# A change to a kernel

A Trainium2 kernel in Tile. Each change is traced through the code before it is run; then its result is given, and at the end why.

## The inputs

From the reference program:

~~~python
D_MODEL = 2048
BATCH = 1
SEQ = 256
DEPTH = 2
CHUNK = 64
Q_BLOCK = 128
D_MIX = D_MODEL
D_POOL = D_MIX // 2
D_DIFF = D_MIX - D_POOL
POOL_WINDOWS = (2, 4, 8, 16)
N_POOL_GROUPS = len(POOL_WINDOWS)
POOL_GROUP_DIM = D_POOL // N_POOL_GROUPS
DIFF_HEADS = 8
DIFF_V_DIM = D_DIFF // DIFF_HEADS
DIFF_QK_DIM = DIFF_V_DIM // 2
D_QK = DIFF_HEADS * 2 * DIFF_QK_DIM
D_IN = 2 * D_POOL + 2 * D_QK + 2 * D_DIFF
ROPE_THETA = 10000.0
EPS = 1e-6
NEG_INF = -1e30
kernel_name = "hybrid_pool_diffattn_sandwich_adaln"
_drawn_inputs = setup_inputs
def setup_inputs(seed: int = 0) -> dict:
    key = jax.random.key(seed)
    ks = jax.random.split(key, 20)
    f32 = jnp.float32
    nrm = lambda k, shape, s: jax.random.normal(k, shape, f32) * s
    x = jax.random.normal(ks[0], (BATCH, SEQ, D_MODEL), f32)
    c = jax.random.normal(ks[1], (BATCH, D_MODEL), f32)
    offset = jax.random.randint(ks[2], (BATCH, 1), 0, 8192, dtype=jnp.int32)
    positions = offset + jnp.arange(SEQ, dtype=jnp.int32)[None, :]
    return {
        "x": x,
        "c": c,
        "positions": positions,
        "w_ada": nrm(ks[3], (DEPTH, D_MODEL, 3 * D_MODEL), 0.1 * D_MODEL ** -0.5),
        "b_ada": nrm(ks[4], (DEPTH, 3 * D_MODEL), 0.01),
        "g_pre": 1.0 + nrm(ks[5], (DEPTH, D_MODEL), 0.02),
        "w_in": nrm(ks[6], (DEPTH, D_MODEL, D_IN), D_MODEL ** -0.5),
        "w_pool": nrm(ks[7], (DEPTH, N_POOL_GROUPS, POOL_GROUP_DIM, POOL_GROUP_DIM), POOL_GROUP_DIM ** -0.5),
        "pool_scale": 1.0 + nrm(ks[8], (DEPTH, D_POOL), 0.02),
        "lambda_q1": nrm(ks[9], (DEPTH, DIFF_QK_DIM), 0.1),
        "lambda_k1": nrm(ks[10], (DEPTH, DIFF_QK_DIM), 0.1),
        "lambda_q2": nrm(ks[11], (DEPTH, DIFF_QK_DIM), 0.1),
        "lambda_k2": nrm(ks[12], (DEPTH, DIFF_QK_DIM), 0.1),
        "subln_g": 1.0 + nrm(ks[13], (DEPTH, DIFF_V_DIM), 0.02),
        "w_out": nrm(ks[14], (DEPTH, D_MIX, D_MODEL), D_MIX ** -0.5),
        "g_post": 1.0 + nrm(ks[15], (DEPTH, D_MODEL), 0.02),
    }
def setup_inputs(seed=0):
    import zlib
    import numpy as np
    out = dict(_drawn_inputs(seed))
    spreads = {}
    factors = {'pool_scale': 3.661, 'lambda_q1': 3.883, 'subln_g': 3.893, 'g_post': 2.684}
    for name, (base, spread) in spreads.items():
        noise = np.random.default_rng([zlib.crc32(name.encode()), seed]).standard_normal(out[name].shape)
        drawn = base * np.exp(spread * noise) if base else spread * noise
        out[name] = __import__('jax').numpy.asarray(drawn.astype(out[name].dtype))
    for name, factor in factors.items():
        out[name] = (out[name] * factor).astype(out[name].dtype)
    return out
~~~

## The kernel

This version passes the check below.

~~~python
import math
from contextlib import ExitStack
import numpy as np
import concourse.bass as bass
import concourse.tile as tile
from concourse import mybir
from concourse._compat import with_exitstack
F32 = mybir.dt.float32
F32R = mybir.dt.float32r
BF16 = mybir.dt.bfloat16
I32 = mybir.dt.int32
AF = mybir.ActivationFunctionType
ALU = mybir.AluOpType
AX = mybir.AxisListType
PSUM = bass.MemoryType.PSUM
DEPTH = 2
S = 256
D = 2048
P = 128
NST = S // P
KT = D // P
NB = 512
H = 8
DQK = 64
HALF = 32
CHUNK = 64
WINDOWS = (2, 4, 8, 16)
EPS = 1e-6
NEG = -1e30
SCALE = 1.0 / math.sqrt(DQK)
LAM_INIT = [0.8 - 0.6 * math.exp(-0.3 * i) for i in range(DEPTH)]
INV_FREQ = (
    1.0, 0.7498942, 0.56234133, 0.4216965, 0.31622776, 0.23713736, 0.17782794, 0.13335215,
    0.1, 0.07498942, 0.056234129, 0.042169649, 0.031622775, 0.023713738, 0.017782794, 0.013335215,
    0.01, 0.0074989423, 0.0056234132, 0.0042169648, 0.0031622779, 0.0023713738, 0.0017782794, 0.0013335215,
    0.001, 0.00074989418, 0.00056234130, 0.00042169649, 0.00031622778, 0.00023713738, 0.00017782794, 0.00013335215,
)
U, GP, Q, K, V, GD = (0, 1), (2, 3), (4, 5), (6, 7), (8, 9), (10, 11)
def _pi_parts():
    hi, lo = 2 * math.pi, 2.4492935982947064e-16
    parts, rem = [], hi
    for _ in range(5):
        q = 2.0 ** (math.floor(math.log2(rem)) - 7)
        p = math.floor(rem / q) * q
        parts.append(p)
        rem -= p
    last = parts[:2] + [(hi - parts[0] - parts[1]) + lo]
    return parts, last
class Unit:
    def __init__(self, w, l, nb, k, first, last, more):
        self.w, self.l, self.nb, self.k = w, l, nb, k
        self.first, self.last, self.more = first, last, more
        self.extras = []
        self.group, self.far = 0, False
class Kern:
    def __init__(self, ctx, tc, a, out):
        self.tc, self.nc, self.a, self.out = tc, tc.nc, a, out
        pool = lambda name, bufs, **kw: ctx.enter_context(tc.tile_pool(name=name, bufs=bufs, **kw))
        self.cp = pool("cp", 1)
        self.sp = pool("sp", 2)
        self.zp = pool("zp", 12)
        self.hp = pool("hp", 9)
        self.rawp = pool("rawp", 4)
        self.wp = pool("wp", 3)
        self.adap = pool("adap", 3)
        self.tp = pool("tp", 4)
        self.pp = pool("pp", 2)
        self.accp = pool("accp", 4, space=PSUM)
        self.psp = pool("psp", 4, space=PSUM)
        self.dp = pool("dp", 2, space=bass.MemoryType.DRAM)
        self.names = 0
        self.live = 0
    def name(self, s):
        self.names += 1
        return f"{s}{self.names}"
    def t(self, pool, shape, tag, dt=F32, **kw):
        return pool.tile(shape, dt, tag=tag, name=self.name(tag), **kw)
    def ps(self):
        self.live += 1
        return self.t(self.psp, [P, 512], "ps")
    def setup(self):
        nc, a, cp = self.nc, self.a, self.cp
        c_row = [self.t(self.adap, [1, D // 2], "ada") for _ in range(2)]
        for i in range(2):
            nc.sync.dma_start(c_row[i], a["c"][:, i * D // 2 : (i + 1) * D // 2])
        self.pos_i = self.t(cp, [P, NST], "posi", I32)
        nc.sync.dma_start(self.pos_i, a["positions"])
        self.invf = self.t(cp, [P, HALF], "invf")
        nc.sync.dma_start(self.invf, a["invf"])
        self.cols = self.t(cp, [P, DEPTH, 80], "cols")
        nc.sync.dma_start(self.cols, a["cols"])
        self.ident = self.t(cp, [P, P], "ident")
        nc.sync.dma_start(self.ident, a["ident"])
        self.ones = self.t(cp, [1, P], "ones")
        nc.vector.memset(self.ones, 1.0)
        self.halfpi = self.t(cp, [P, 1], "halfpi")
        nc.vector.memset(self.halfpi, math.pi / 2)
        self.ind = self.t(cp, [1, P], "ind", BF16)
        nc.vector.memset(self.ind, 0.0)
        nc.vector.memset(self.ind[:, 0:CHUNK], 1.0)
        self.neg = self.t(cp, [1, CHUNK], "neg", BF16)
        nc.vector.memset(self.neg, NEG)
        self.sqj = self.t(cp, [P, NB], "sqj", BF16)
        self.load_x()
        self.cb = self.t(cp, [P, D], "cb")
        for j in range(4):
            b = self.ps()
            nc.tensor.matmul(b, self.ones, c_row[j // 2][0:1, (j % 2) * 512 : (j % 2 + 1) * 512], start=True, stop=True)
            nc.scalar.copy(self.cb[:, j * 512 : (j + 1) * 512], b)
            if j == 2:
                self.xss = self.t(self.sp, [P, NST, 4], "xss")
                for i in range(4):
                    self.square(0, i)
        self.live -= 4
        self.rope_angles()
        self.b1 = self.t(cp, [P, DEPTH, 32], "b1")
        nc.vector.tensor_scalar(self.b1, self.cols[:, :, 16:48], 1.0, None, op0=ALU.add)
        self.mod = [self.t(cp, [P, 2, 48], f"mod{l}") for l in range(DEPTH)]
        self.A = [self.t(cp, [P, KT], f"A{l}") for l in range(DEPTH)]
        self.B = [self.t(cp, [P, KT], f"B{l}") for l in range(DEPTH)]
    def load_x(self):
        self.x = [self.t(self.cp, [P, D], f"x{st}") for st in range(NST)]
        for st in range(NST):
            self.nc.sync.dma_start(self.x[st], self.a["x"][st * P : (st + 1) * P, :])
    def late_setup(self):
        nc, a, cp = self.nc, self.a, self.cp
        self.band = self.t(cp, [P, 4, 272], "band")
        nc.sync.dma_start(self.band, a["band"])
        lam = self.t(self.tp, [P, DEPTH, 4, DQK], "t2")
        nc.sync.dma_start(lam.rearrange("p l v d -> p (l v d)"), a["lam"].partition_broadcast(P))
        for _ in range(self.LAG):
            yield 0
        self.nlam = self.t(cp, [P, DEPTH], "nlam")
        prod = self.t(self.tp, [P, 2 * DEPTH, DQK], "t2")
        for l in range(DEPTH):
            for j in range(2):
                nc.vector.tensor_tensor(prod[:, 2 * l + j, :], lam[:, l, 2 * j, :], lam[:, l, 2 * j + 1, :], op=ALU.mult)
        dots = self.t(self.sp, [P, 2 * DEPTH], "lamdots")
        nc.vector.tensor_reduce(dots, prod, axis=AX.X, op=ALU.add)
        ex = self.t(self.sp, [P, DEPTH, 2], "lamexp")
        nc.scalar.activation(ex.rearrange("p l j -> p (l j)"), dots, AF.Exp)
        for l in range(DEPTH):
            nc.vector.scalar_tensor_tensor(
                self.nlam[:, l : l + 1], ex[:, l, 1:2], LAM_INIT[l], ex[:, l, 0:1], op0=ALU.subtract, op1=ALU.subtract
            )
    def rope_angles(self):
        nc, cp = self.nc, self.cp
        v = nc.vector
        W = NST * HALF
        ft, it = self.t(self.tp, [P, 5, W], "t2"), self.t(self.tp, [P, 2, W], "t2", I32)
        pos = self.t(cp, [P, NST], "posf")
        v.tensor_copy(pos, self.pos_i)
        ang, nf, nh, nl, mag = (ft[:, i, :] for i in range(5))
        ni, hi_i = it[:, 0, :], it[:, 1, :]
        for st in range(NST):
            v.tensor_scalar(ang[:, st * HALF : (st + 1) * HALF], self.invf, pos[:, st : st + 1], None, op0=ALU.mult)
        parts, last = _pi_parts()
        inv = 1.0 / (2 * math.pi)
        sh = 8192.0
        v.tensor_scalar(ni, ang, inv, None, op0=ALU.mult)
        v.tensor_copy(nf, ni)
        v.tensor_scalar(hi_i, nf, 1.0 / sh, None, op0=ALU.mult)
        v.tensor_copy(nh, hi_i)
        v.scalar_tensor_tensor(nl, nh, -sh, nf, op0=ALU.mult, op1=ALU.add)
        terms = [(41000.0 * sh * p, nh, sh * p) for p in parts] + [(sh / 2 * p, nl, p) for p in parts]
        terms.sort(key=lambda z: -z[0])
        for _, n, c in terms:
            v.scalar_tensor_tensor(ang, n, -c, ang, op0=ALU.mult, op1=ALU.add)
        v.tensor_scalar(ni, ang, inv, None, op0=ALU.mult)
        v.tensor_copy(nf, ni)
        for c in last:
            v.scalar_tensor_tensor(ang, nf, -c, ang, op0=ALU.mult, op1=ALU.add)
        v.scalar_tensor_tensor(mag, ang, -1.0, ang, op0=ALU.mult, op1=ALU.max)
        self.mag, self.ang = mag, ang
    def rope_sines(self):
        nc, cp = self.nc, self.cp
        mag, ang = self.mag, self.ang
        self.cos = [self.t(cp, [P, NST, HALF], f"cos{i}") for i in range(2)]
        self.sin = [self.t(cp, [P, NST, 2, HALF], f"sin{i}") for i in range(2)]
        cos, sin = self.cos[1], self.sin[1]
        nc.scalar.activation(cos.rearrange("p s d -> p (s d)"), mag, AF.Sin, bias=self.halfpi, scale=-1.0)
        a3 = ang.rearrange("p (s d) -> p s d", s=NST)
        nc.scalar.activation(sin[:, :, 1, :], a3, AF.Sin)
    def rope_tables(self):
        v, cos, sin = self.nc.vector, self.cos[1], self.sin[1]
        v.tensor_scalar(sin[:, :, 0, :], sin[:, :, 1, :], -1.0, None, op0=ALU.mult)
        v.tensor_scalar(self.cos[0], cos, SCALE, None, op0=ALU.mult)
        v.tensor_scalar(self.sin[0], sin, SCALE, None, op0=ALU.mult)
    def rsqrt(self, ss, n, mul, tag):
        gp = self.nc.gpsimd
        x, h = (self.t(self.sp, [P, n], tag + i) for i in "xh")
        yi = self.t(self.sp, [P, n], tag + "y", I32)
        y = yi.bitcast(F32)
        gp.tensor_scalar(x, ss, mul, EPS, op0=ALU.mult, op1=ALU.add)
        self.guess(yi, x)
        for _ in range(3):
            gp.tensor_tensor(h, y, y, op=ALU.mult)
            gp.tensor_tensor(h, h, x, op=ALU.mult)
            gp.tensor_scalar(h, h, -0.5, 1.5, op0=ALU.mult, op1=ALU.add)
            gp.tensor_tensor(y, y, h, op=ALU.mult)
        return y
    def guess(self, yi, x):
        v = self.nc.vector
        v.tensor_scalar(yi, x.bitcast(I32), 1, None, op0=ALU.logical_shift_right)
        v.tensor_scalar(yi, yi, -1, 0x5F3759DF, op0=ALU.mult, op1=ALU.add)
    def rms(self, parts, tag):
        v = self.nc.vector
        s1, x, u, h = (self.t(self.sp, [P, 1], tag + i) for i in "sxuh")
        yi = self.t(self.sp, [P, 1], tag + "y", I32)
        y = yi.bitcast(F32)
        v.tensor_reduce(s1, parts, axis=AX.X, op=ALU.add)
        yield y
        v.tensor_scalar(x, s1, 1.0 / D, EPS, op0=ALU.mult, op1=ALU.add)
        yield y
        v.tensor_scalar(yi, x.bitcast(I32), 1, None, op0=ALU.logical_shift_right)
        v.tensor_scalar(u, x, -0.5, None, op0=ALU.mult)
        yield y
        v.tensor_scalar(yi, yi, -1, 0x5F3759DF, op0=ALU.mult, op1=ALU.add)
        yield y
        for _ in range(3):
            v.scalar_tensor_tensor(h, y, u, y, op0=ALU.mult, op1=ALU.mult)
            yield y
            v.scalar_tensor_tensor(y, h, 1.5, y, op0=ALU.add, op1=ALU.mult)
            yield y
    def together(self, *gens):
        got, left = [None] * len(gens), list(range(len(gens)))
        while left:
            for i in list(left):
                try:
                    got[i] = next(gens[i])
                except StopIteration:
                    left.remove(i)
        return got
    def split(self, src, shape, hi_tag, lo_tag, pool):
        parts = [self.t(pool, shape, tag, F32R) for tag in (hi_tag, lo_tag)]
        self.split_into(*parts, src)
        return parts
    def split_into(self, hi, lo, src):
        self.nc.scalar.copy(hi, src)
        self.nc.vector.tensor_tensor(lo, src, hi.bitcast(F32), op=ALU.subtract)
    def ada_load(self, lead=False):
        if self.to_load:
            l, nt, i = self.to_load.pop(0)
            w = self.t(self.zp, [P, D // 2], "z") if lead else self.t(self.adap, [P, D // 2], "ada")
            self.nc.sync.dma_start(w, self.a["w_ada"][l, nt][:, i * D // 2 : (i + 1) * D // 2])
            self.loaded.append(w)
    def ada(self, l, nt, i, load=True):
        w = self.loaded.pop(0)
        self.nc.vector.scalar_tensor_tensor(
            w, w, 1.0, self.cb[:, i * D // 2 : (i + 1) * D // 2], op0=ALU.mult, op1=ALU.mult,
            accum_out=self.mod[l][:, i, nt : nt + 1],
        )
        if load:
            self.ada_load()
        if i and 16 <= nt < 32:
            self.ab(l, nt - 16)
            self.made[l] = nt - 15
            kp = (nt - 16) // 2
            if nt % 2 and l == self.l and kp not in self.begun:
                self.side.insert(0, self.begin_h(l, kp))
        if i and nt == 47:
            self.side.insert(0, self.gate(l))
    def ab(self, l, kt):
        v = self.nc.vector
        sl, m = slice(kt, kt + 1), self.mod[l]
        sc = slice(16 + kt, 17 + kt)
        v.scalar_tensor_tensor(self.A[l][:, sl], m[:, 0, sc], m[:, 1, sc], self.b1[:, l, sl], op0=ALU.add, op1=ALU.add)
        v.tensor_tensor(self.A[l][:, sl], self.A[l][:, sl], self.cols[:, l, 48 + kt : 49 + kt], op=ALU.mult)
        v.scalar_tensor_tensor(self.B[l][:, sl], m[:, 0, sl], m[:, 1, sl], self.cols[:, l, sl], op0=ALU.add, op1=ALU.add)
    def gate(self, l):
        nc = self.nc
        col = self.t(self.sp, [P, KT], "gcol")
        nc.vector.tensor_tensor(col, self.mod[l][:, 0, 32:48], self.mod[l][:, 1, 32:48], op=ALU.add)
        nc.vector.tensor_tensor(col, col, self.b1[:, l, 16:32], op=ALU.add)
        nc.vector.tensor_tensor(col, col, self.cols[:, l, 64:80], op=ALU.mult)
        yield 1
        b = self.ps()
        nc.tensor.transpose(b[0:KT, 0:P], col, self.ident)
        yield 0
        row = self.t(self.sp, [KT, P], "grow", bufs=1)
        nc.scalar.copy(row, b[0:KT, 0:P])
        self.live -= 1
        far = self.t(self.dp, [1, D], "gate")
        nc.sync.dma_start(far.rearrange("o (k p) -> (o k) p", p=P), row)
        while len(self.cat) < 4 or not self.pooled >= 4:
            yield 0
        self.G = self.t(self.cp, [P, D], "Gw")
        nc.sync.dma_start(self.G, far.partition_broadcast(P))
        self.G_made = True
    def square(self, st, j):
        self.nc.scalar.activation(
            self.sqj, self.x[st][:, j * 512 : (j + 1) * 512], AF.Square, accum_out=self.xss[:, st, j : j + 1]
        )
    def pre_norm(self):
        s1 = self.t(self.sp, [P, NST], "xs1")
        self.nc.vector.tensor_reduce(s1, self.xss, axis=AX.X, op=ALU.add)
        r = self.rsqrt(s1, NST, 1.0 / D, "xr")
        self.xr = [r[:, st : st + 1] for st in range(NST)]
    def begin_h(self, l, kp, lead=False):
        self.begun.add(kp)
        self.leading += lead
        return self.make_h(l, kp, lead)
    def make_h(self, l, kp, lead=False):
        nc = self.nc
        eng = nc.vector if lead else nc.gpsimd
        xn = self.t(self.tp, [P, NST, S], "t2")
        for st in range(NST):
            eng.tensor_scalar(xn[:, st, :], self.x[st][:, kp * S : (kp + 1) * S], self.xr[st], None, op0=ALU.mult)
        yield 1
        b = self.ps()
        for i in range(2):
            for st in range(NST):
                nc.tensor.transpose(b[:, i * S + st * P : i * S + (st + 1) * P], xn[:, st, i * P : (i + 1) * P], self.ident)
        yield 0
        while self.leading and not lead:
            yield 0
        hf = self.t(self.tp, [P, 2, S], "hf", bufs=2)
        parts = [self.t(self.hp, [P, 2, S], tag, F32R) for tag in ("hhi", "hlo")]
        for i in range(2):
            kt = 2 * kp + i
            while kt >= self.made[l]:
                yield 0
            nc.scalar.activation(
                hf[:, i, :], b[:, i * S : (i + 1) * S], AF.Identity,
                bias=self.B[l][:, kt : kt + 1], scale=self.A[l][:, kt : kt + 1],
            )
            if lead:
                hi, lo = (p[:, i, :] for p in parts)
                nc.scalar.copy(hi, hf[:, i, :])
                yield 0
                nc.vector.tensor_tensor(lo, hf[:, i, :], hi.bitcast(F32), op=ALU.subtract)
        self.live -= 1
        if lead:
            self.leading -= 1
        else:
            self.split_into(*parts, hf)
        self.h[kp] = parts
    def load(self, u):
        u.raw = self.t(self.rawp, [P, 2, NB], "raw")
        self.nc.sync.dma_start(u.raw, self.a[u.w][u.l, u.nb][:, u.k : u.k + 2, :])
    def mm(self, u, acc, sts=range(NST)):
        nc = self.nc
        hi, lo = u.parts
        kw = {"skip_group_check": True} if u.more else {}
        lh, ll = (self.h if u.w == "w_in" else self.cat)[u.k // 2]
        for i in range(2):
            order = [(st, p) for st in sts for p in ((lh, hi), (lh, lo), (ll, hi))]
            if u is self.units[0]:
                order = [(st, p) for p in ((lh, hi), (ll, hi), (lh, lo)) for st in sts]
            f = u.first and i == 0 and not u.more
            e = u.last and i == 1
            seen = {st: 0 for st in sts}
            for st, (a, b) in order:
                seen[st] += 1
                nc.tensor.matmul(
                    acc[st], a[:, i, st * P : (st + 1) * P], b[:, i, :], start=f and seen[st] == 1, stop=e and seen[st] == 3, **kw
                )
    def accs(self):
        return [self.t(self.accp, [P, NB], "acc") for _ in range(NST)]
    DEEP, RAW, ADA = 2, 4, 3
    BANKS = 4
    TURN = 1
    SHARE = True
    LATE, LAG = 40, 6
    START = [1, 2]
    RATE = {(0, 0): 0.92, (0, 1): 0.8, (1, 0): 0.8, (1, 1): 1.0}
    ORDER = [Q[0], GD[0], K[0], GD[1], Q[1], GP[0], K[1], GP[1], V[0], U[0], U[1], V[1]]
    def plan(self):
        extras = []
        for l in range(DEPTH):
            for kt in range(KT):
                extras += [(l, nt, i) for nt in (kt, 16 + kt) for i in range(2)]
            extras += [(l, 32 + nt, i) for nt in range(KT) for i in range(2)]
        self.to_load = list(extras)
        units = []
        lead = []
        credit = 0.0
        kp_at = [[None] * 8 for _ in range(DEPTH)]
        def take(to):
            e = extras.pop(0)
            to.append(e)
            if e[2] and 16 <= e[1] < 32 and e[1] % 2:
                kp_at[e[0]][(e[1] - 16) // 2] = len(units) + 3
        while kp_at[0][self.START[0] - 1] is None:
            take(lead)
        for i in range(8):
            if kp_at[0][i]:
                kp_at[0][i] = 0
        for l in range(DEPTH):
            done, ended, visits = [0] * 12, [], []
            if l:
                kp_at[l] = [None if t is None else 0 for t in kp_at[l]]
            while len(ended) < 12:
                for b in range(12):
                    if done[b] == 8:
                        continue
                    av = sum(1 for t in kp_at[l] if t is not None and t <= len(units))
                    if av <= done[b]:
                        while kp_at[l][done[b]] is None:
                            take(units[-1].extras)
                        av = done[b] + 1
                    for kp in range(done[b], av):
                        u = Unit("w_in", l, b, 2 * kp, kp == done[b], kp == av - 1, done[b] > 0)
                        u.end = av == 8
                        units.append(u)
                        credit += self.RATE[l, 0]
                        while credit >= 1 and extras:
                            take(u.extras)
                            credit -= 1
                    done[b] = av
                    if av == 8:
                        ended.append(b)
            block = dict(zip(ended, self.ORDER))
            for u in units:
                if u.w == "w_in" and u.l == l:
                    u.nb = block[u.nb]
            out = [(nb, 0, 4) for nb in range(4)] + [(nb, 4, 8) for nb in (2, 3, 0, 1)]
            for nb, k0, k1 in out:
                if nb == 2 and k0:
                    while extras and extras[0][0] == l:
                        take(units[-2].extras)
                for kp in range(k0, k1):
                    last = kp == k1 - 1 and (k1 == 8 or nb < 2)
                    u = Unit("w_out", l, nb, 2 * kp, kp == 0 or kp == k0 and nb < 2, last, nb < 2 and k0 > 0)
                    u.end = kp == 7
                    units.append(u)
                    credit += self.RATE[l, 1]
                    if k0 and nb == 1:
                        u.group, u.far = 2 * l + 1, True
                    while credit >= 1 and extras and not u.group:
                        take(u.extras)
                        credit -= 1
            while l + 1 < DEPTH and kp_at[l + 1][self.START[l + 1] - 1] is None:
                take(units[-9].extras)
        for l in range(1, DEPTH):
            i = next(i for i, u in enumerate(units) if u.l == l)
            for u in units[i : i + 4]:
                u.group = 2 * l
            for u in units[i + 3 : i + 4 + self.DEEP]:
                u.far = True
        return lead, units
    def run(self):
        lead, self.units = self.plan()
        self.loaded, self.side = [], []
        self.made, self.leading = [0] * DEPTH, 0
        self.at, self.needs, self.pairs, self.turning, self.pools = 0, {}, 0, False, False
        self.setup()
        self.begin_layer(0)
        for i in range(len(lead)):
            if i == len(lead) - 1:
                self.load(self.units[0])
            self.ada_load(True)
        for i in range(1, self.RAW):
            self.load(self.units[i])
            if i <= self.ADA:
                self.ada_load()
        for i, e in enumerate(lead):
            if i == 1:
                for j in range(4):
                    self.square(1, j)
                self.pre_norm()
                self.rope_sines()
            if i == 3:
                for kp in range(self.START[0]):
                    self.side.append(self.begin_h(0, kp, True))
            self.ada(*e, load=False)
            self.advance()
            if i == 4:
                self.rope_tables()
            if i == len(lead) - 2:
                self.nc.scalar.copy(*self.begin_split(0))
        self.end_split(0)
        while self.side:
            self.advance()
        for i in range(1, self.DEEP):
            self.split_unit(i)
        for l in range(DEPTH):
            self.layer(l)
    def split_unit(self, i):
        if i < len(self.units):
            self.nc.scalar.copy(*self.begin_split(i))
            self.end_split(i)
    def begin_split(self, i):
        u = self.units[i]
        where = [(self.zp, "z")] * 2 if u.far else [(self.wp, "whi"), (self.wp, "wlo")]
        u.parts = [self.t(pool, [P, 2, NB], tag, F32R) for pool, tag in where]
        return u.parts[0], u.raw
    def end_split(self, i):
        u = self.units[i]
        self.nc.vector.tensor_tensor(u.parts[1], u.raw, u.parts[0].bitcast(F32), op=ALU.subtract)
        if i + self.RAW < len(self.units):
            self.load(self.units[i + self.RAW])
    def advance(self):
        for g in list(self.side):
            if g not in self.needs:
                self.step(g)
            while g in self.needs and self.live + abs(self.needs[g]) <= self.BANKS:
                self.step(g)
                if self.needs.get(g, 0) >= 0:
                    break
    def step(self, g):
        try:
            self.needs[g] = next(g)
        except StopIteration:
            self.needs.pop(g, None)
            self.side.remove(g)
    def drain(self, cond):
        while not cond():
            self.advance()
    def slot(self):
        i = self.at
        u = self.units[i]
        self.start(i)
        nxt = self.units[i + 1] if i + 1 < len(self.units) else None
        if nxt and u.last and nxt.first and nxt.w == u.w and nxt.l == u.l and nxt.more:
            self.preload(i + 1)
        self.mm(u, self.acc[u.w, u.nb])
        self.at += 1
        self.over(u)
    def start(self, i):
        u = self.units[i]
        self.split_unit(i + self.DEEP)
        if self.after:
            self.after.pop(0)()
        if u.first and (u.w, u.nb) not in self.acc:
            self.preload(i)
    def over(self, u):
        if u.last:
            self.after.append(lambda: (self.end_visit if u.w == "w_in" else self.end_out)(u))
    def group(self):
        us = [u for u in self.units[self.at :] if u.group == self.units[self.at].group]
        for u in us:
            self.start(self.at)
            self.mm(u, self.acc[u.w, u.nb], [0])
            self.at += 1
        yield
        for u in us:
            self.mm(u, self.acc[u.w, u.nb], [1])
        yield us
    def beside(self, u):
        self.advance()
        for e in u.extras:
            self.ada(*e)
    def preload(self, i):
        u = self.units[i]
        self.acc[u.w, u.nb] = acc = self.accs()
        if u.more:
            z = self.z if u.w == "w_in" else self.y
            for st in range(NST):
                if st and u.last and self.SHARE:
                    self.nc.vector.tensor_copy(acc[st], z[u.nb][:, st, :])
                else:
                    self.nc.scalar.copy(acc[st], z[u.nb][:, st, :])
    def begin_layer(self, l):
        self.l = l
        self.h, self.begun = {}, set()
        self.load_small(l)
        self.done, self.turned, self.pooled = set(), set(), 0
        self.z, self.y, self.acc, self.after = {}, {}, {}, []
        self.cat = {}
        self.G_made = False
        self.n = 0
    def layer(self, l):
        while self.units[self.at].w == "w_in":
            u = self.units[self.at]
            self.drain(lambda: u.k // 2 in self.h)
            self.slot()
            self.beside(u)
            self.n += 1
            if self.n == self.LATE and l == 0:
                self.side.append(self.late_setup())
            if self.n == self.LATE + 8:
                self.side.append(self.load_pool_weights(l))
        while self.after:
            self.after.pop(0)()
        self.tail(l)
    def end_visit(self, u):
        nc, nb = self.nc, u.nb
        acc = self.acc.pop(("w_in", nb))
        if u.k // 2 == 0 or nb not in self.z:
            self.z[nb] = self.t(self.zp, [P, NST, NB], "z")
        z = self.z[nb]
        if u.end and nb in Q + K:
            self.rope(nb, acc)
        else:
            for st in range(NST):
                nc.scalar.activation(z[:, st, :], acc[st], AF.Silu if nb in GP + GD and u.end else AF.Copy)
        if u.end:
            self.done.add(nb)
            self.finished(u.l, nb)
    def load_small(self, l):
        nc = self.nc
        self.wps = self.t(self.cp, [P, 8, S], "Gw")
        self.subln = self.t(self.cp, [P, P], "subln")
    def load_pool_weights(self, l):
        nc = self.nc
        nc.sync.dma_start(self.subln, self.a["subln_g"][l : l + 1, :].partition_broadcast(P))
        nc.sync.dma_start(self.wps, self.a["w_pool"][l])
        wp = self.wps.rearrange("p (g c) d -> p g c d", g=4)
        pss = []
        for g in (0, 2):
            pss.append(self.t(self.tp, [P, 2, S], "t2"))
            nc.sync.dma_start(
                pss[-1].rearrange("p g d -> p (g d)"), self.a["pool_scale"][l : l + 1, g * S : (g + 2) * S].partition_broadcast(P)
            )
        for _ in range(self.LAG):
            yield 0
        nc.gpsimd.tensor_scalar(self.subln, self.subln, 1.0 - LAM_INIT[l], None, op0=ALU.mult)
        for g in (0, 2):
            for ct in range(2):
                w = wp[:, g : g + 2, ct, :]
                nc.gpsimd.tensor_tensor(w, w, pss[g // 2], op=ALU.mult)
            yield 0
    def finished(self, l, nb):
        if nb in GD:
            z = self.z[nb]
            for st in range(NST):
                zz = z[:, st, :].rearrange("p (h d) -> p h d", h=4)
                self.nc.gpsimd.tensor_tensor(zz, zz, self.subln.unsqueeze(1).to_broadcast([P, 4, P]), op=ALU.mult)
        for b in range(2):
            if nb in (U[b], GP[b]) and {U[b], GP[b]} <= self.done:
                self.side += [self.pool_group(l, 2 * b), self.pool_group(l, 2 * b + 1)]
            if nb in (Q[b], K[b], V[b], GD[b]) and {Q[b], K[b], V[b], GD[b]} <= self.done:
                self.side += [self.heads(l, 2 * b), self.heads(l, 2 * b + 1)]
    def rope(self, nb, acc):
        nc, v = self.nc, self.nc.vector
        z = self.z[nb]
        self.drain(lambda: not self.turning)
        self.turning = True
        rot = []
        cos, sin = (x[0 if nb in Q else 1] for x in (self.cos, self.sin))
        for st in range(NST):
            zz = acc[st].rearrange("p (g e d) -> p g e d", e=2, d=HALF)
            t1 = self.t(self.tp, [P, 8, 2, HALF], "rt", bufs=3)
            t2 = self.t(self.tp, [P, 8, 2, HALF], "rt", bufs=3)
            cosb = cos[:, st, :].unsqueeze(1).to_broadcast([P, 16, HALF])
            v.tensor_tensor(t1.rearrange("p g e d -> p (g e) d"), zz.rearrange("p g e d -> p (g e) d"), cosb, op=ALU.mult)
            for e in range(2):
                sb = sin[:, st, e, :].unsqueeze(1).to_broadcast([P, 8, HALF])
                v.tensor_tensor(t2[:, :, e, :], zz[:, :, 1 - e, :], sb, op=ALU.mult)
            v.tensor_tensor(t1, t1, t2, op=ALU.add)
            rot.append(t1.rearrange("p g e d -> p (g e d)"))
        def turn():
            for _ in range(self.TURN):
                yield 0
            for st in range(NST):
                yield 1
                b = self.ps()
                for h in range(4):
                    nc.tensor.transpose(b[:, h * P : (h + 1) * P], rot[st][:, h * P : (h + 1) * P], self.ident)
                yield 0
                nc.scalar.copy(z[:, st, :], b)
                self.live -= 1
            self.turning = False
            self.turned.add(nb)
        self.side.insert(0, turn())
    def heads(self, l, hp):
        nc, v, gp = self.nc, self.nc.vector, self.nc.gpsimd
        blk, h0 = hp // 2, 2 * (hp % 2)
        qT, kT, vz, gz = (self.z[i[blk]] for i in (Q, K, V, GD))
        sm = lambda tag, n, dt=F32: self.t(self.sp, [P, n], tag, dt)
        nm, s, rs = sm("nm", 8), sm("s", 8), sm("rs", 8)
        while self.pairs >= 2 or not {Q[blk], K[blk]} <= self.turned:
            yield 0
        self.pairs += 1
        p, bank = [], {}
        for h in range(2):
            yield -2 if h else 2
            c = slice((h0 + h) * P, (h0 + h + 1) * P)
            for m in range(2):
                bank[h, m] = b = self.ps()
                r = slice(m * DQK, (m + 1) * DQK)
                for t, o in ((0, b[:, 0:P]), (1, b[:, P : 3 * P])):
                    nk = (t + 1) * P
                    nc.tensor.matmul(o, qT[r, t, c], kT[r, 0 : t + 1, c], start=True, stop=False)
                    nc.tensor.matmul(o[:, nk - CHUNK : nk], self.ind, self.neg, start=False, stop=True)
            yield 0
            p0 = self.t(self.tp, [P, 2, P], "t1")
            p1 = self.t(self.tp, [P, 2, S], "t2")
            p.append((p0, p1))
            for m in range(2):
                b = bank[h, m]
                parts = ((0, b[:, 0:P]), (1, b[:, P : 3 * P]))
                e = [slice(4 * h + 2 * t + m, 4 * h + 2 * t + m + 1) for t in range(2)]
                for t, o in parts:
                    v.tensor_reduce(nm[:, e[t]], o, axis=AX.X, op=ALU.max, negate=True)
                for t, o in parts:
                    nc.scalar.activation(p[h][t][:, m, :], o, AF.Exp, bias=nm[:, e[t]], accum_out=s[:, e[t]])
                self.live -= 1
        v.reciprocal(rs, s)
        s2 = s.rearrange("p (j m) -> p j m", m=2)
        r2 = rs.rearrange("p (j m) -> p j m", m=2)
        co = sm("co", 4)
        v.scalar_tensor_tensor(co, s2[:, :, 0], self.nlam[:, l : l + 1], r2[:, :, 1], op0=ALU.mult, op1=ALU.mult)
        for h in range(2):
            for t in range(2):
                q = p[h][t]
                a = co[:, 2 * h + t : 2 * h + t + 1]
                v.scalar_tensor_tensor(q[:, 0, :], q[:, 1, :], a, q[:, 0, :], op0=ALU.mult, op1=ALU.add)
        yield 2
        bt = [self.ps() for _ in range(2)]
        for h in range(2):
            for t in range(2):
                for j in range(t + 1):
                    nc.tensor.transpose(bt[h][:, (t + j) * P : (t + j + 1) * P], p[h][t][:, 0, j * P : (j + 1) * P], self.ident)
        self.pairs -= 1
        yield 0
        av = self.ps()
        for h in range(2):
            aT = self.t(self.pp, [P, 3, P], "aT")
            nc.scalar.copy(aT.rearrange("p i q -> p (i q)"), bt[h][:, 0 : 3 * P])
            self.live -= 1
            hs = slice((h0 + h) * P, (h0 + h + 1) * P)
            o = av[:, 2 * h * P : (2 * h + 1) * P]
            nc.tensor.matmul(o, aT[:, 0, :], vz[:, 0, hs], start=True, stop=True)
            o = av[:, (2 * h + 1) * P : (2 * h + 2) * P]
            nc.tensor.matmul(o, aT[:, 1, :], vz[:, 0, hs], start=True, stop=False)
            nc.tensor.matmul(o, aT[:, 2, :], vz[:, 1, hs], start=False, stop=True)
        yield 0
        ss = sm("ass", 4)
        for i in range(4):
            nc.scalar.activation(
                self.sqj[:, i * P : (i + 1) * P], av[:, i * P : (i + 1) * P], AF.Square, scale=rs[:, 2 * i : 2 * i + 1],
                accum_out=ss[:, i : i + 1],
            )
        yf = self.rsqrt(ss, 4, 1.0 / P, "ar")
        f = sm("af", 4)
        gp.tensor_tensor(f, yf, r2[:, :, 0], op=ALU.mult)
        yield 0
        yield 0
        for i in range(4):
            h, t = i // 2, i % 2
            g = gz[:, t, (h0 + h) * P : (h0 + h + 1) * P]
            v.scalar_tensor_tensor(g, av[:, i * P : (i + 1) * P], f[:, i : i + 1], g, op0=ALU.mult, op1=ALU.mult)
        self.live -= 1
        yield from self.make_cat(gz, h0, 4 + hp)
    def make_cat(self, z, c0, kp):
        nc = self.nc
        yield 1
        b = self.ps()
        for i in range(2):
            for st in range(NST):
                nc.tensor.transpose(
                    b[:, i * S + st * P : i * S + (st + 1) * P], z[:, st, (c0 + i) * P : (c0 + i + 1) * P], self.ident
                )
        yield 0
        self.live -= 1
        self.cat[kp] = self.split(b.rearrange("p (i s) -> p i s", i=2), [P, 2, S], "hhi", "hlo", self.hp)
    def pool_group(self, l, g):
        nc = self.nc
        half, gg = g // 2, g % 2
        u, gp = self.z[U[half]], self.z[GP[half]]
        yield 1
        b = self.ps()
        for ct in range(2):
            c = slice((2 * gg + ct) * P, (2 * gg + ct + 1) * P)
            o = b[:, ct * S : (ct + 1) * S]
            bd = self.band[:, g, :]
            nc.tensor.matmul(o[:, P:S], u[:, 1, c], bd[:, P : 2 * P], start=True, stop=False)
            nc.tensor.matmul(o[:, P : P + 16], u[:, 0, c], bd[:, 2 * P : 2 * P + 16], start=False, stop=True)
            nc.tensor.matmul(o[:, 0:P], u[:, 0, c], bd[:, 0:P], start=True, stop=True)
        yield 0
        while self.pools:
            yield 0
        self.pools = True
        pt = self.t(self.tp, [P, 2, S], "hf", bufs=2)
        nc.scalar.copy(pt.rearrange("p c s -> p (c s)"), b)
        self.live -= 1
        yield 1
        m = self.ps()
        for st in range(NST):
            for ct in range(2):
                nc.tensor.matmul(
                    m[:, st * S : (st + 1) * S], pt[:, ct, st * P : (st + 1) * P], self.wps[:, 2 * g + ct, :],
                    start=ct == 0, stop=ct == 1,
                )
        self.pools = False
        self.pooled += 1
        yield 0
        zz = gp[:, :, gg * S : (gg + 1) * S]
        nc.vector.tensor_tensor(zz, m.rearrange("p (t d) -> p t d", t=2), zz, op=ALU.mult)
        self.live -= 1
        yield from self.make_cat(gp, 2 * gg, g)
    def end_out(self, u):
        acc = self.acc.pop(("w_out", u.nb))
        self.y[u.nb] = self.t(self.zp, [P, NST, NB], "z")
        for st in range(NST):
            if u.end:
                self.end_y(u.nb, acc, st)
            else:
                self.nc.scalar.copy(self.y[u.nb][:, st, :], acc[st])
    def end_y(self, nb, acc, st):
        nc = self.nc
        nc.scalar.activation(self.sqj, acc[st], AF.Square, accum_out=self.yss[:, st, nb : nb + 1])
        nc.vector.tensor_tensor(self.y[nb][:, st, :], acc[st], self.G[:, nb * NB : (nb + 1) * NB], op=ALU.mult)
    def residual(self, l, st, y, r, blocks):
        nc = self.nc
        for nb in blocks:
            c = slice(nb * NB, (nb + 1) * NB)
            nc.vector.scalar_tensor_tensor(self.x[st][:, c], y[nb][:, st, :], r, self.x[st][:, c], op0=ALU.mult, op1=ALU.add)
            if l == DEPTH - 1:
                nc.sync.dma_start(self.out[st * P : (st + 1) * P, c], self.x[st][:, c])
            else:
                self.square(st, nb)
    def half_h(self, l, st):
        nc, v = self.nc, self.nc.vector
        xn, b = {}, {}
        for kp in self.lead:
            xn[kp] = self.t(self.tp, [P, S], "t1")
            v.tensor_scalar(xn[kp], self.x[st][:, kp * S : (kp + 1) * S], self.xr[st], None, op0=ALU.mult)
        for kp in self.lead:
            b[kp] = self.ps()
            for i in range(2):
                nc.tensor.transpose(b[kp][:, i * P : (i + 1) * P], xn[kp][:, i * P : (i + 1) * P], self.ident)
        yield
        for kp in self.lead:
            hf = self.t(self.tp, [P, 2, P], "t1")
            for i in range(2):
                kt = 2 * kp + i
                nc.scalar.activation(
                    hf[:, i, :], b[kp][:, i * P : (i + 1) * P], AF.Identity,
                    bias=self.B[l][:, kt : kt + 1], scale=self.A[l][:, kt : kt + 1],
                )
            self.live -= 1
            self.split_into(*(p[:, :, st * P : (st + 1) * P] for p in self.h[kp]), hf)
        yield
    def tail(self, l):
        self.yss = self.t(self.sp, [P, NST, 4], "yss")
        while not self.units[self.at].group:
            u = self.units[self.at]
            self.drain(lambda: u.k // 2 in self.cat)
            if u.end:
                self.drain(lambda: self.G_made)
            self.slot()
            self.beside(u)
        self.turn_over(l)
    def turn_over(self, l):
        more = l + 1 < DEPTH
        y, nb, yss = self.y, self.units[self.at].nb, self.yss
        g = self.group()
        next(g)
        acc = self.acc["w_out", nb]
        y[nb] = self.t(self.zp, [P, NST, NB], "z")
        self.end_y(nb, acc, 0)
        next(g)
        self.xss = self.t(self.sp, [P, NST, 4], "xss")
        order = [2, 3, 0, 1]
        (r,) = self.together(self.rms(yss[:, 0, :], "ya"))
        self.residual(l, 0, y, r, order)
        self.end_y(nb, acc, 1)
        if not more:
            (r,) = self.together(self.rms(yss[:, 1, :], "yb"))
            self.residual(l, 1, y, r, order)
            return
        r, x0 = self.together(self.rms(yss[:, 1, :], "yb"), self.rms(self.xss[:, 0, :], "xa"))
        self.begin_layer(l + 1)
        l += 1
        us = [u for u in self.units[self.at :] if u.group == 2 * l]
        self.lead = sorted({u.k // 2 for u in us})
        self.begun.update(self.lead)
        for kp in self.lead:
            self.h[kp] = [self.t(self.hp, [P, 2, S], tag, F32R) for tag in ("hhi", "hlo")]
        self.xr = [x0, None]
        half = self.half_h(l, 0)
        next(half)
        self.residual(l - 1, 1, y, r, order[:1])
        next(half)
        g = self.group()
        next(g)
        self.residual(l - 1, 1, y, r, order[1:])
        (self.xr[1],) = self.together(self.rms(self.xss[:, 1, :], "xb"))
        half = self.half_h(l, 1)
        next(half)
        next(half)
        us = next(g)
        for kp in range(self.made[l] // 2):
            if kp not in self.begun:
                self.side.append(self.begin_h(l, kp))
        for u in us:
            self.over(u)
            self.beside(u)
        self.n += len(us)
@with_exitstack
def tile_trunk(ctx: ExitStack, tc: tile.TileContext, a, out):
    ctx.enter_context(tc.manual_schedule())
    Kern(ctx, tc, a, out).run()
def _constants():
    s = np.arange(S)
    band = np.zeros((4, S, S), np.float32)
    for g, w in enumerate(WINDOWS):
        d = s[None, :] - s[:, None]
        cnt = np.minimum(s + 1, w).astype(np.float32)
        band[g] = np.where((d >= 0) & (d < w), np.float32(1) / cnt[None, :], np.float32(0)) - np.eye(S, dtype=np.float32)
    blocks = np.concatenate([band[:, :P, :P], band[:, P:, P:], band[:, :P, P : P + 16]], axis=2)
    return {
        "invf": np.broadcast_to(np.array(INV_FREQ, np.float32), (P, HALF)),
        "ident": np.eye(P, dtype=np.float32),
        "band": blocks.transpose(1, 0, 2),
    }
def kernel(**inputs):
    import concourse.bacc as bacc
    from concourse.bass_utils import run_bass_kernel_spmd
    i = {k: np.asarray(v) for k, v in inputs.items()}
    cols = lambda v: v.reshape(DEPTH, -1, P).transpose(2, 0, 1)
    host = {
        "x": i["x"].reshape(S, D),
        "c": i["c"].reshape(1, D),
        "positions": i["positions"].reshape(NST, P).T,
        "cols": np.concatenate([cols(i["b_ada"]), cols(i["g_pre"]), cols(i["g_post"])], axis=2),
        "lam": np.stack([i[k] for k in ("lambda_q1", "lambda_k1", "lambda_q2", "lambda_k2")], axis=1).reshape(1, -1),
        "subln_g": i["subln_g"],
        "pool_scale": i["pool_scale"],
        "w_ada": i["w_ada"].transpose(0, 2, 1).reshape(DEPTH, 48, P, D),
        "w_in": i["w_in"].reshape(DEPTH, KT, P, 12, NB).transpose(0, 3, 2, 1, 4),
        "w_out": i["w_out"].reshape(DEPTH, KT, P, 4, NB).transpose(0, 3, 2, 1, 4),
        "w_pool": i["w_pool"].reshape(DEPTH, 4, 2, P, S).transpose(0, 3, 1, 2, 4).reshape(DEPTH, P, 8, S),
        **_constants(),
    }
    host = {k: np.ascontiguousarray(v) for k, v in host.items()}
    nc = bacc.Bacc("TRN2", target_bir_lowering=False, num_devices=1)
    arrays, args = {}, {}
    for k, v in host.items():
        arrays[f"in_{k}"] = v
        args[k] = nc.dram_tensor(f"in_{k}", v.shape, mybir.dt.from_np(v.dtype), kind="ExternalInput").ap()
    out = nc.dram_tensor("out_0", (S, D), F32, kind="ExternalOutput").ap()
    with tile.TileContext(nc) as tc:
        tile_trunk(tc, args, out)
    r = run_bass_kernel_spmd(nc, [arrays], core_ids=[0])
    return np.asarray(r.results[0]["out_0"]).reshape(1, S, D)
~~~

## The check

Each version is built for the chip and then run in the instruction-level simulator with its race detector on. The run must end, and the outputs must be finite and agree with the reference within bounds. A version can fail by a data race, a semaphore race, a deadlock, NaN or inf, wrong values, a read of memory that it has not written, or a refusal by the build. The simulator fills memory that was never written with NaN and refuses most reads of bytes that still belong to an earlier tile. Tile gives a tile its slot at its first write; tiles of one tag take their slots in the order in which the code first writes them, while other ready work may be reordered; a deadlock over slots is found when the kernel is built. The race detector takes semaphore waits and drains, with what follows from them, as order. Queue order serves between TensorE's matmuls and transposes, except in the row-tile case below; on another engine it does not order a compute instruction's write after an earlier compute instruction's read, whatever the distance. It also counts as data races, when nothing orders them, two engines on one PSUM bank and 32-partition quadrant, reads included; two matmuls from different row tiles of one tiling mode into one bank and quadrant; and two Pool instructions in which different Q7 cores both read or both write the same 16 partitions, the cores being counted from each operand's start partition. A wait on an engine's compute instruction covers its earlier compute instructions. Most reads of SBUF or PSUM bytes last written under another tensor's name are refused, padding included.

## Change 1, to the kernel above

~~~diff
--- before.py
+++ after.py
@@ -51,7 +51,7 @@
         self.w, self.l, self.nb, self.k = w, l, nb, k
         self.first, self.last, self.more = first, last, more
         self.extras = []
-        self.group, self.far = 0, False
+        self.group, self.far, self.deep, self.quiet = 0, False, 0, False
 class Kern:
     def __init__(self, ctx, tc, a, out):
         self.tc, self.nc, self.a, self.out = tc, tc.nc, a, out
@@ -222,14 +222,16 @@
             yield y
             v.scalar_tensor_tensor(y, h, 1.5, y, op0=ALU.add, op1=ALU.mult)
             yield y
-    def together(self, *gens):
-        got, left = [None] * len(gens), list(range(len(gens)))
+    def together(self, *gens, lag=0):
+        got, left, turn = [None] * len(gens), list(range(len(gens))), 0
         while left:
             for i in list(left):
-                try:
-                    got[i] = next(gens[i])
-                except StopIteration:
-                    left.remove(i)
+                if turn >= i * lag:
+                    try:
+                        got[i] = next(gens[i])
+                    except StopIteration:
+                        left.remove(i)
+            turn += 1
         return got
     def split(self, src, shape, hi_tag, lo_tag, pool):
         parts = [self.t(pool, shape, tag, F32R) for tag in (hi_tag, lo_tag)]
@@ -362,6 +364,7 @@
     TURN = 1
     SHARE = True
     LATE, LAG = 40, 6
+    QUIET = 1
     START = [1, 2]
     RATE = {(0, 0): 0.92, (0, 1): 0.8, (1, 0): 0.8, (1, 1): 1.0}
     ORDER = [Q[0], GD[0], K[0], GD[1], Q[1], GP[0], K[1], GP[1], V[0], U[0], U[1], V[1]]
@@ -404,7 +407,7 @@
                         u.end = av == 8
                         units.append(u)
                         credit += self.RATE[l, 0]
-                        while credit >= 1 and extras:
+                        while credit >= 1 and extras and len(u.extras) < 2:
                             take(u.extras)
                             credit -= 1
                     done[b] = av
@@ -427,7 +430,8 @@
                     credit += self.RATE[l, 1]
                     if k0 and nb == 1:
                         u.group, u.far = 2 * l + 1, True
-                    while credit >= 1 and extras and not u.group:
+                    u.quiet = k0 == 4 and (nb == 1 or nb == 0 and kp >= 4 + self.QUIET)
+                    while credit >= 1 and extras and not u.quiet and len(u.extras) < 2:
                         take(u.extras)
                         credit -= 1
             while l + 1 < DEPTH and kp_at[l + 1][self.START[l + 1] - 1] is None:
@@ -436,8 +440,12 @@
             i = next(i for i, u in enumerate(units) if u.l == l)
             for u in units[i : i + 4]:
                 u.group = 2 * l
-            for u in units[i + 3 : i + 4 + self.DEEP]:
-                u.far = True
+            units[i + 3].far = True
+            units[i + 2].deep = units[i + 3].deep = 1
+        for i, u in enumerate(units):
+            if u.far and units[i - 1].w == "w_out" and not units[i - 1].far:
+                for j in range(4):
+                    units[i - 4 + j].deep = 3 + j
         return lead, units
     def run(self):
         lead, self.units = self.plan()
@@ -472,14 +480,13 @@
         self.end_split(0)
         while self.side:
             self.advance()
-        for i in range(1, self.DEEP):
-            self.split_unit(i)
+        self.split_to(self.DEEP - 1)
         for l in range(DEPTH):
             self.layer(l)
-    def split_unit(self, i):
-        if i < len(self.units):
-            self.nc.scalar.copy(*self.begin_split(i))
-            self.end_split(i)
+    def split_to(self, i):
+        while self.cut <= min(i, len(self.units) - 1):
+            self.nc.scalar.copy(*self.begin_split(self.cut))
+            self.end_split(self.cut)
     def begin_split(self, i):
         u = self.units[i]
         where = [(self.zp, "z")] * 2 if u.far else [(self.wp, "whi"), (self.wp, "wlo")]
@@ -487,6 +494,7 @@
         return u.parts[0], u.raw
     def end_split(self, i):
         u = self.units[i]
+        self.cut = i + 1
         self.nc.vector.tensor_tensor(u.parts[1], u.raw, u.parts[0].bitcast(F32), op=ALU.subtract)
         if i + self.RAW < len(self.units):
             self.load(self.units[i + self.RAW])
@@ -519,7 +527,7 @@
         self.over(u)
     def start(self, i):
         u = self.units[i]
-        self.split_unit(i + self.DEEP)
+        self.split_to(i + (u.deep or self.DEEP))
         if self.after:
             self.after.pop(0)()
         if u.first and (u.w, u.nb) not in self.acc:
@@ -852,7 +860,7 @@
             (r,) = self.together(self.rms(yss[:, 1, :], "yb"))
             self.residual(l, 1, y, r, order)
             return
-        r, x0 = self.together(self.rms(yss[:, 1, :], "yb"), self.rms(self.xss[:, 0, :], "xa"))
+        x0, r = self.together(self.rms(self.xss[:, 0, :], "xa"), self.rms(yss[:, 1, :], "yb"), lag=4)
         self.begin_layer(l + 1)
         l += 1
         us = [u for u in self.units[self.at :] if u.group == 2 * l]
@@ -863,11 +871,11 @@
         self.xr = [x0, None]
         half = self.half_h(l, 0)
         next(half)
-        self.residual(l - 1, 1, y, r, order[:1])
+        self.residual(l - 1, 1, y, r, order[:2])
         next(half)
+        self.residual(l - 1, 1, y, r, order[2:])
         g = self.group()
         next(g)
-        self.residual(l - 1, 1, y, r, order[1:])
         (self.xr[1],) = self.together(self.rms(self.xss[:, 1, :], "xb"))
         half = self.half_h(l, 1)
         next(half)
@@ -876,6 +884,7 @@
         for kp in range(self.made[l] // 2):
             if kp not in self.begun:
                 self.side.append(self.begin_h(l, kp))
+        self.split_to(self.at - 1 + self.DEEP)
         for u in us:
             self.over(u)
             self.beside(u)
~~~

### Trace

1. Diff, in order.
   - `Unit` gains `deep`, `quiet`.
   - `together` gains `lag`: the start turn of each generator on DVE.
   - `QUIET = 1`, and `len(u.extras) < 2`, move `ada` work between units.
   - `quiet` replaces `not u.group` in the w_out extras.
   - `far` (tag `z` instead of `whi`/`wlo`) shrinks from three units after a turn-over to one, and `deep` is set on two units there and on four units before the w_out group.
   - `split_unit` becomes `split_to`, driven by `self.cut`. Tags `whi`, `wlo`, `z` and `raw` are touched.
   - `turn_over` swaps the order of the `rms` generators, moves all of `residual(l-1, 1)` ahead of the w_in group, and adds a `split_to` after it.

2. Is `self.cut` set before its first read? `run` calls `self.end_split(0)` before `self.split_to(self.DEEP - 1)`, and `end_split` writes `self.cut = i + 1`, so cut is 1. Then `split_to(1)` cuts unit 1 and leaves cut 2, as the old `range(1, 2)` did. `start(0)` cuts 2. Each cut loads i + 4 into `raw` with 4 slots; the raw of unit i was last read by the line just before. This closes.

3. `together` with `lag=4`: i = 0 (`xa`) runs from turn 0, and i = 1 (`yb`) from turn 4. `got` order is x0, r and the unpacking agrees. If one generator ended before turn 4, `left` would still hold the other and `turn` would advance, so the loop ends. Tags `xa*` and `yb*` are separate. The values are unchanged.

4. Extras. Are any lost? The cap leaves credit over, which is used by later units. Before nb 2 with k0 = 4, `while extras and extras[0][0] == l` takes the rest of the layer without a cap. Group units of w_out have nb == 1 and k0 == 4, hence quiet, hence no extras, which matters because `turn_over` never calls `beside` for them. `units[-9]` is nb 3, kp 7, an ordinary slot. `kp_at` still forces the needed `take`s. No extra is dropped.

5. Lookahead before the w_out group. Let g be the first far unit (nb 1, kp 4) and n = g + 4 the first unit of layer 1. Units g-4..g-1 get deep 3, 4, 5, 6, so the cuts reach g-1, g+1, g+3, g+5.
   At `start(g-4)` cut is g-2. Units g-2 and g-1 are cut. `whi` has 3 slots holding g-4, g-3, g-2, so g-1 needs the slot of g-4, whose matmuls come just after in the code. Can that cycle? `mm(g-4)` needs its own parts, written earlier, and the accumulator of nb 0, which `slot(g-5)` preloaded because `u.last`, `nxt.first` and `nxt.more` hold. Nothing later on ScalarE or VectorE is needed, so PE reaches those matmuls and frees the slot. It costs a stall only.

6. `z` slots at this point. `cat[7]` has been drained, so the z tiles of w_in are past their last reads. At `start(g-2)`: y1 partial, y2, y3 and eight far parts make 11. At `start(g)` y0 makes 12. The y1 partial was read by `preload(g)` in `slot(g-1)`, so new y1 takes its place. 12 of 12 fit. At `start(g-1)` n and n+1 are cut into wp slots of g-3 and g-2, whose matmuls are already issued. This closes.

7. The w_in group of layer 1, units n..n+3, group 2. Only `units[i + 3].far = True`, so n+3 lies in `z` and n+4 lies in `wp`. Trips of `start`:
   - `start(n)`: deep 0, so DEEP 2; cuts n+2 into wp. It takes the slot of g-1, which is done. wp now holds n, n+1, n+2.
   - `start(n+1)`: cuts n+3 into `z`; slots are free once `mm(g, [1])` is done.
   - `start(n+2)`: deep 1, target n+3, nothing.
   - `start(n+3)`: deep 1, target n+4; cut is n+4, so the loop condition `self.cut <= n+4` holds and unit n+4 is cut.

8. Which slot does the `whi` of n+4 get? `self.wp = pool("wp", 3)` has three, held by n, n+1, n+2. `group()` has so far issued only `self.mm(u, ..., [0])` on them; `self.mm(u, ..., [1])` reads the same parts after the second `next(g)`. So the slot of n is released only after the st = 1 matmuls of n.

9. What do those matmuls need? They read `self.h[kp]` at columns 128..255, written by `half_h(l, 1)`: VectorE `tensor_scalar` for xn, transposes, a ScalarE `activation` Identity, then `split_into` with `nc.scalar.copy` and a VectorE subtract. It also needs `self.xr[1]` from `rms(..., "xb")` on VectorE. In code order all of that stands after the `nc.scalar.copy` of the hi part of n+4, and after the VectorE subtract into its lo part.

10. Is anything between able to free the slot? The moved `residual` lines now precede the group and do not touch wp. The new `self.split_to(self.at - 1 + self.DEEP)` comes after `us = next(g)`, with at = n+4, target n+5: too late for n+4, and consistent with n+4 having been cut already. The removed `far` flags covered n+3, n+4 and n+5, which put n+4 and n+5 into `z` and kept this cycle open.

11. Could ScalarE run the half_h activations before the copy? The kernel enters `tc.manual_schedule()`, so the engines take the code's order, and the Trainium skill's PSUM page states that the ScalarE and VectorE queues are strict FIFO. ScalarE: copy(n+4) waits for the release by `mm(n, [1])` on PE; that matmul waits for `half_h(1)` on ScalarE, queued behind copy(n+4). VectorE has the same shape: the subtract of n+4 waits for the copy, with `rms` "xb" behind it. The cycle is closed. Only a scheduler that hoists the later work over the blocked copy would escape.

12. Remaining places. Layer 1's last group: `min(i, len(self.units) - 1)` bounds the cuts. `residual(order[2:])` ahead of the group reads y tiles already written, and `xss` is complete before "xb". `half` only needs blocks 0 and 1 of x (kp 0 and 1), whose st 0 was updated earlier; for st 1 all blocks are done. No race is seen.

13. Weighing: the values, extras and `z` counts hold. The cut of n+4 at `start(n+3)` asks for a fourth wp slot while three are pinned by matmuls that need ScalarE and VectorE work behind it. With the order fixed by the code this is met while slots are given out at build. The forecast is a deadlock over slots, with some doubt left for reordering.

Verdict before the run: it deadlocks (chance of passing: 17 in 100).

### Result

The version deadlocked.

~~~text
DeadlockException: Deadlock detected!
Tile whi927_4192 (needed by I-4194, InstTensorCopy from kernel.py::488) is waiting for a slot of tag 'whi' of pool 'wp' (bufs=3); all of that tag's slots are held by whi879_3981, whi882_3987, whi917_4158.
Tile raw929_4196 (needed by I-4197, InstDMACopy from kernel.py::342) is waiting for a slot of tag 'raw' of pool 'rawp' (bufs=4); all of that tag's slots are held by raw881_3985, raw884_3991, raw919_4162, raw924_4176.
If the tiles on a line above must be live at the same time, raise bufs= for their tag or give some of them another tag.
  line 935, in kernel: with tile.TileContext(nc) as tc:
~~~

## Trying a fix

Steps 7 to 11 found this fault. `whi927` is the hi part of unit n+4; its holders `whi879`, `whi882` and `whi917` belong to n, n+1 and n+2. `raw929`, the load of n+8, waits behind it: `raw881` is the raw of n+4. Unit n+4 belongs in `z`.

~~~diff
--- before.py
+++ after.py
@@ -441,5 +441,5 @@
             for u in units[i : i + 4]:
                 u.group = 2 * l
-            units[i + 3].far = True
+            units[i + 3].far = units[i + 4].far = True
             units[i + 2].deep = units[i + 3].deep = 1
         for i, u in enumerate(units):
~~~

The cut of n+4 at `start(n+3)` now takes two `z` slots, so no `wp` slot pinned by the second half of the group is asked for. The y tiles and the eight far parts have had their last use in code order by then, so n+3 and n+4 hold four of 12 slots. Unit n+5 is cut into `wp` after the group. What remains is a fault that the build had not yet reached, mainly in layer 1. Chance of passing: 88 in 100.

The patched version passed the check.

The run confirms that with n+4 in `z` the cycle over the `wp` slots is gone and that no second fault was behind it; the patched version was not run on a chip. The patch cures the fault and adds no wait for the second pass of the group. It gives up a part of the change: two units at that turn-over are `far` instead of one, which costs two more `z` slots while n+4 is held.

## Why change 1 failed

The rule, which the message gives, is that a tile waits until a slot of its own tag is free. A slot counts as held while matmuls that the code has yet to issue read it, here the `[1]` pass of `group()`. Before the change the `far` flag protected these lines: what was cut inside the group beyond the pinned units went to tag `z`, whose slots had earlier last uses.

On a chip. The build stops while the instructions are being ordered, so no program exists and nothing reaches a chip.

The trace in hindsight. Steps 7 to 11 decided it. The recount of targets g-1, g+1, g+3 and g+5, and of 11 then 12 `z` tiles, agrees with the code. Step 12 is false in one aside: "`half` only needs blocks 0 and 1 of x (kp 0 and 1)". A kp spans 256 columns and a block 512, so kp 0 and 1 are both in block 0. Step 11 left a doubt about `manual_schedule()`; the result settles it for this build, since no reordering rescued it. The patched version passed with both `deep` values left at 1, so the cut of n+4 inside the group, before the second pass, passes the check once its tag is `z`.

To carry over. When a change alters how far ahead tiles are cut or which tag they use, count the slots at each cut inside a group whose second pass is issued later, and check whether that pass needs ScalarE or VectorE work queued behind the waiting cut.
